# A change to a kernel

A Trainium2 kernel in Tile for eight cores. Each change is traced through the code before it is run; then its result is given, and at the end why.

## The inputs

From the reference program:

~~~python
D_MODEL = 1024
BATCH = 1
SEQ = 1024
DEPTH = 1
N_MIXERS = 2
EXPAND = 2
D_INNER = EXPAND * D_MODEL
SSD_HEAD_DIM = 64
SSD_HEADS = D_INNER // SSD_HEAD_DIM
SSD_GROUPS = 8
SSD_STATE = 128
SSD_CONV = 5
SSD_CHUNK = 128
CONV_DIM = D_INNER + 2 * SSD_GROUPS * SSD_STATE
SSD_IN = D_INNER + CONV_DIM + 2 * SSD_HEADS
POOL_WINDOWS = (2, 4, 8, 16)
POOL_GROUPS = len(POOL_WINDOWS)
POOL_GROUP_DIM = D_INNER // POOL_GROUPS
POOL_IN = 2 * D_INNER
EPS = 1e-6
DT_MIN = 1e-3
DT_MAX = 1e-1
kernel_name = "bidir_ssd_pool_hybrid"
_drawn_inputs = setup_float32
def setup_float32(seed: int = 0) -> dict:
    key = jax.random.key(0)
    ks = jax.random.split(key, 20)
    n_ssd = len(range(0, DEPTH, N_MIXERS))
    n_pool = DEPTH - n_ssd
    f32 = jnp.float32
    x = jax.random.normal(ks[0], (BATCH, SEQ, D_MODEL), f32)
    norm_w = 1.0 + 0.02 * jax.random.normal(ks[1], (DEPTH, D_MODEL), f32)
    ssd_w_in = jax.random.normal(ks[2], (n_ssd, D_MODEL, SSD_IN), f32) * D_MODEL ** -0.5
    ssd_conv_w = jax.random.normal(ks[3], (n_ssd, SSD_CONV, CONV_DIM), f32) * SSD_CONV ** -0.5
    ssd_conv_b = 0.02 * jax.random.normal(ks[4], (n_ssd, CONV_DIM), f32)
    dt0 = jnp.exp(jax.random.uniform(ks[5], (n_ssd, 2, SSD_HEADS), f32,
                                     math.log(DT_MIN), math.log(DT_MAX)))
    ssd_dt_bias = dt0 + jnp.log(-jnp.expm1(-dt0))
    ssd_a_log = jnp.log(jax.random.uniform(ks[6], (n_ssd, 2, SSD_HEADS), f32, 1.0, 16.0))
    ssd_d = 1.0 + 0.1 * jax.random.normal(ks[7], (n_ssd, SSD_HEADS), f32)
    ssd_norm_w = 1.0 + 0.02 * jax.random.normal(ks[8], (n_ssd, D_INNER), f32)
    ssd_w_out = jax.random.normal(ks[9], (n_ssd, D_INNER, D_MODEL), f32) * D_INNER ** -0.5
    pool_w_in = jax.random.normal(ks[10], (n_pool, D_MODEL, POOL_IN), f32) * D_MODEL ** -0.5
    pool_mix_w = jax.random.normal(ks[11], (n_pool, POOL_GROUPS, POOL_GROUP_DIM, POOL_GROUP_DIM),
                                   f32) * POOL_GROUP_DIM ** -0.5
    pool_scale = 1.0 + 0.1 * jax.random.normal(ks[12], (n_pool, D_INNER), f32)
    pool_w_out = jax.random.normal(ks[13], (n_pool, D_INNER, D_MODEL), f32) * D_INNER ** -0.5
    final_norm_w = 1.0 + 0.02 * jax.random.normal(ks[14], (D_MODEL,), f32)
    return {"x": x, "norm_w": norm_w,
            "ssd_w_in": ssd_w_in, "ssd_conv_w": ssd_conv_w, "ssd_conv_b": ssd_conv_b,
            "ssd_dt_bias": ssd_dt_bias, "ssd_a_log": ssd_a_log, "ssd_d": ssd_d,
            "ssd_norm_w": ssd_norm_w, "ssd_w_out": ssd_w_out,
            "pool_w_in": pool_w_in, "pool_mix_w": pool_mix_w, "pool_scale": pool_scale,
            "pool_w_out": pool_w_out, "final_norm_w": final_norm_w}
def setup_float32(seed=0):
    import zlib
    import numpy as np
    out = dict(_drawn_inputs(seed))
    spreads = {}
    factors = {}
    for name, (base, spread) in spreads.items():
        noise = np.random.default_rng([zlib.crc32(name.encode()), seed]).standard_normal(out[name].shape)
        drawn = base * np.exp(spread * noise) if base else spread * noise
        out[name] = __import__('jax').numpy.asarray(drawn.astype(out[name].dtype))
    for name, factor in factors.items():
        out[name] = (out[name] * factor).astype(out[name].dtype)
    return out
def setup_inputs():
    return {k: jnp.asarray(v).astype(jnp.bfloat16) for k, v in setup_float32(0).items()}
~~~

## The kernel

This version passes the check below.

~~~python
from concourse import mybir
import concourse.bass as bass
ALL = ("core_a", "core_b", "hbm")
BF = mybir.dt.bfloat16
F32 = mybir.dt.float32
AF = mybir.ActivationFunctionType
OP = mybir.AluOpType
EPS = 1e-6
GROUPS = [list(range(8))]
def input_shard_spec():
    return {
        "ssd_w_out": (None, None, ALL),
        "ssd_d": (None, ALL),
        "ssd_dt_bias": (None, None, ALL),
        "ssd_a_log": (None, None, ALL),
    }
def kernel(tc, ins, outs):
    nc = tc.nc
    V, G, S, T, SP = nc.vector, nc.gpsimd, nc.scalar, nc.tensor, nc.sync
    x, win, wout = ins["x"], ins["ssd_w_in"], ins["ssd_w_out"]
    convw, convb = ins["ssd_conv_w"], ins["ssd_conv_b"]
    out = outs[0]
    LNEXP = "natural_log_exp_and_others"
    order = [3, 4, 2, 5, 1, 6, 0, 7]
    forder = [0, 7, 1, 6, 2, 5, 3, 4]
    ck = lambda c: slice(128 * c, 128 * c + 128)
    with (
        tc.sbuf_pool(name="const", bufs=1) as cp,
        tc.sbuf_pool(name="big", bufs=1) as bp,
        tc.sbuf_pool(name="work", bufs=3) as wp,
        tc.sbuf_pool(name="rep", bufs=3) as rp,
        tc.sbuf_pool(name="row", bufs=2) as qp,
        tc.psum_pool(name="psA", bufs=5) as pA,
        tc.psum_pool(name="psC", bufs=3) as pC,
        tc.manual_schedule(),
    ):
        ident = cp.tile([128, 128], BF, name="ident")
        masks = cp.tile([128, 2, 128], BF, name="masks")
        smask = cp.tile([128, 2, 128], BF, name="smask")
        ones = cp.tile([128, 128], BF, name="ones")
        epst = cp.tile([128, 1], F32, name="epst")
        nrm = cp.tile([8, 128], BF, name="nrm")
        snrm = cp.tile([16, 128], BF, name="snrm")
        prm = cp.tile([6, 4, 128], BF, name="prm")
        dtb = cp.tile([128, 8], BF, name="dtb")
        alog = cp.tile([128, 8], BF, name="alog")
        drow = cp.tile([128, 4], BF, name="drow")
        xT = bp.tile([128, 8, 1024], BF, name="xT", tag="xT")
        xTn = bp.tile([128, 8, 1024], BF, name="xTn", tag="xTn")
        Wbc = bp.tile([128, 8, 2, 128], BF, name="Wbc", tag="Wbc")
        Wx = bp.tile([128, 8, 256], BF, name="Wx", tag="Wx")
        Wz = bp.tile([128, 8, 256], BF, name="Wz", tag="Wz")
        Wdt64 = bp.tile([128, 8, 2, 32], BF, name="Wdt64")
        Wdt = bp.tile([128, 8, 2, 4], BF, name="Wdt")
        xres = bp.tile([128, 8, 128], BF, name="xres")
        wo = bp.tile([128, 16, 128], BF, name="wo")
        fnw = bp.tile([128, 1024], BF, name="fnw")
        def xload(eng, k):
            eng.dma_start(out=xT[:, k, :], in_=x[0, :, ck(k)], transpose=True)
        V.memset(ones[:], 1.0)
        V.memset(epst[:], EPS)
        def tri(dst, op, pat, mult):
            G.affine_select(out=dst, in_=ones[:], pattern=[[pat, 128]], compare_op=op, fill=0.0,
                            base=0, channel_multiplier=mult)
        wv_ = win[0].rearrange("(k p) c -> p k c", p=128)
        wbc_ = win[0, :, 4096:6144].rearrange("(k p) (b c) -> p k b c", p=128, b=2)
        S.preload_act_table_set(LNEXP)
        for k in range(8):
            xload(SP, k)
        pid_g = G.partition_id()
        G.dma_start(out=nrm[0:8, :], in_=ins["norm_w"][0].rearrange("(k p) -> k p", p=128))
        def wbcload(k0, k1):
            for j in range(2):
                G.dma_start(out=Wbc[:, k0:k1, j], in_=wbc_[:, k0:k1, j, bass.ds(pid_g * 128, 128)])
        wbcload(0, 2)
        tri(ident[:], OP.is_equal, -1, 1)
        wbcload(2, 8)
        G.dma_start(out=Wdt64[:], in_=wv_[:, :, 6144:6208].rearrange("p k (d j) -> p k d j", d=2))
        for q, (o, pt, mu) in enumerate(((OP.is_ge, 1, -1), (OP.is_ge, -1, 1))):
            tri(masks[:, q, :], o, pt, mu)
        for q, (o, pt, mu) in enumerate(((OP.is_gt, -1, 1), (OP.is_gt, 1, -1))):
            tri(smask[:, q, :], o, pt, mu)
        pid_s = SP.partition_id()
        SP.dma_start(out=dtb[:], in_=ins["ssd_dt_bias"][0].flatten().unsqueeze(0).to_broadcast([128, 8]))
        SP.dma_start(out=alog[:], in_=ins["ssd_a_log"][0].flatten().unsqueeze(0).to_broadcast([128, 8]))
        SP.dma_start(out=prm[0:5, 0:2, :], in_=convw[0, :, 2048:4096].rearrange("k (b c) -> k b c", b=2)[:, :, bass.ds(pid_s * 128, 128)])
        SP.dma_start(out=prm[0:5, 2:4, :], in_=convw[0, :, bass.ds(pid_s * 256, 256)].rearrange("k (t p) -> k t p", p=128))
        SP.dma_start(out=prm[5:6, 0:2, :], in_=convb[:, 2048:4096].rearrange("k (b c) -> k b c", b=2)[:, :, bass.ds(pid_s * 128, 128)])
        SP.dma_start(out=prm[5:6, 2:4, :], in_=convb[:, bass.ds(pid_s * 256, 256)].rearrange("k (t p) -> k t p", p=128))
        SP.dma_start(out=drow[:], in_=ins["ssd_d"][:].to_broadcast([128, 4]))
        SP.dma_start(out=snrm[:], in_=ins["ssd_norm_w"][0].rearrange("(k p) -> k p", p=128))
        pre = [bp.tile([128, 1028], BF, name=f"pre{t}") for t in range(4)]
        for t in range(4):
            G.memset(pre[t][:, 0:2], 0.0)
            G.memset(pre[t][:, 1026:1028], 0.0)
        nps = pC.tile([128, 8], BF, name="nps", tag="C")
        T.transpose(nps[:], nrm[:], ident[0:8, 0:8])
        ncol = cp.tile([128, 8], F32, name="ncol")
        V.tensor_copy(ncol[:], nps[:])
        G.tensor_copy(Wdt[:], Wdt64[:, :, :, bass.ds(pid_g * 4, 4)])
        G.dma_start(out=Wx[:], in_=wv_[:, :, bass.ds(pid_g * 256 + 2048, 256)])
        G.dma_start(out=Wz[:], in_=wv_[:, :, bass.ds(pid_g * 256, 256)])
        accBC = [pA.tile([128, 512], F32, name=f"accBC{i}", tag="A") for i in range(4)]
        dtps = pC.tile([128, 8, 8], F32, name="dtps", tag="C")
        ssp = pC.tile([128, 8], F32, name="ssp", tag="C")
        pcol = cp.tile([128, 4, 6], F32, name="pcol")
        pcolb = cp.tile([128, 4, 6], BF, name="pcolb")
        dgw = bp.tile([128, 4, 5, 128], BF, name="dgw", tag="dgw")
        aneg = cp.tile([128, 8], F32, name="aneg")
        sqs = {}
        def dtmm(k):
            for c in range(8):
                T.matmul(dtps[:, c, :], xTn[:, k, ck(c)], Wdt[:, k].rearrange("p a b -> p (a b)"),
                         start=(k == 0 and c == 0), stop=(k == 7), skip_group_check=True)
        def ssmm(k):
            for c in range(8):
                T.matmul(ssp[:, c:c + 1], sqs[k][:, ck(c)], ones[:, 0:1],
                         start=(k == 0 and c == 0), stop=(k == 7), skip_group_check=True)
        for k in range(8):
            sqs[k] = qp.tile([128, 1024], BF, name="sq", tag="sq", bufs=3)
            S.activation(sqs[k][:], xT[:, k, :], AF.Square)
            V.tensor_scalar(xTn[:, k, :], xT[:, k, :], ncol[:, k:k + 1], None, OP.mult)
            for t in range(2):
                for h in range(2):
                    T.matmul(accBC[2 * t + h][:], Wbc[:, k, t, :], xTn[:, k, 512 * h:512 * h + 512],
                             start=(k == 0), stop=(k == 7))
            if k >= 1:
                ssmm(k - 1)
            if k >= 4:
                dtmm(k - 4)
        ssmm(7)
        for k in range(4, 8):
            dtmm(k)
        rl = cp.tile([128, 8], F32, name="rl")
        rlb = cp.tile([128, 8], BF, name="rlb")
        S.activation(rl[:], ssp[:], AF.Ln, scale=1.0 / 1024, bias=epst[:])
        S.activation(rl[:], rl[:], AF.Exp, scale=-0.5)
        V.tensor_copy(rlb[:], rl[:])
        def evac_pre(t, h, ps):
            V.tensor_tensor(pre[t][:, 2 + 512 * h:2 + 512 * h + 512], ps[:], rbc[:, 512 * h:512 * h + 512], OP.mult)
        def xproj(t, h):
            a = pA.tile([128, 512], F32, name="accx", tag="A")
            for k in range(8):
                T.matmul(a[:], Wx[:, k, 128 * t:128 * t + 128], xTn[:, k, 512 * h:512 * h + 512],
                         start=(k == 0), stop=(k == 7))
            return a
        v = cp.tile([128, 8, 8], F32, name="v")
        av = cp.tile([128, 8, 8], F32, name="av")
        dt = cp.tile([128, 8, 8], F32, name="dt")
        dA = cp.tile([128, 8, 8], F32, name="dA")
        ahi = cp.tile([128, 8, 8], BF, name="ahi")
        alo = cp.tile([128, 8, 8], BF, name="alo")
        V.tensor_tensor(v[:], dtps[:], rl[:].unsqueeze(2).to_broadcast([128, 8, 8]), OP.mult)
        V.tensor_tensor(v[:], v[:], dtb[:].unsqueeze(1).to_broadcast([128, 8, 8]), OP.add)
        V.scalar_tensor_tensor(av[:], v[:], -1.0, v[:], OP.mult, OP.max)
        S.activation(av[:], av[:], AF.Exp, scale=-1.0)
        S.activation(av[:], av[:], AF.Ln, bias=1.0)
        S.activation(aneg[:], alog[:], AF.Exp)
        V.tensor_scalar(aneg[:], aneg[:], -1.0, None, OP.mult)
        pps = pC.tile([128, 4, 6], BF, name="pps", tag="C")
        for t in range(4):
            T.transpose(pps[:, t, :], prm[:, t, :], ident[0:6, 0:6])
        ax = {0: xproj(0, 0)}
        rbc = bp.tile([128, 1024], F32, name="rbc")
        for h in range(2):
            rps = pC.tile([128, 4, 128], F32, name="rps", tag="C")
            for j in range(4):
                T.matmul(rps[:, j, :], rlb[:, 4 * h + j:4 * h + j + 1].to_broadcast([128, 128]), ident[:], start=True, stop=True)
            S.copy(rbc[:, 512 * h:512 * h + 512], rps[:].rearrange("p a b -> p (a b)"))
        V.scalar_tensor_tensor(dt[:], v[:], 0.0, av[:], OP.max, OP.add)
        V.tensor_tensor(dA[:], dt[:], aneg[:].unsqueeze(1).to_broadcast([128, 8, 8]), OP.mult)
        V.tensor_copy(ahi[:], dA[:])
        V.tensor_tensor(alo[:], dA[:], ahi[:], OP.subtract)
        V.tensor_copy(pcol[:], pps[:])
        V.tensor_copy(pcolb[:], pps[:])
        scol = cp.tile([128, 16], F32, name="scol")
        res = {}
        Ps = {}
        def re_build(c, eng):
            r = rp.tile([128, 2, 4, 128], BF, name="RE", tag="RE" if eng is G else "REv")
            eng.tensor_tensor(r[:], masks[:].unsqueeze(2).to_broadcast([128, 2, 4, 128]),
                              ahi[:, c, :].rearrange("p (d h) -> p d h", d=2).unsqueeze(3).to_broadcast([128, 2, 4, 128]),
                              OP.mult)
            res[c] = r
        def decay(c):
            r = res[c]
            ep = pC.tile([128, 512], F32, name="ep", tag="C")
            T.matmul(ep[:], smask[:, 0, :], r[:, 0].rearrange("p h l -> p (h l)"), start=True, stop=False)
            T.matmul(ep[:], smask[:, 1, :], r[:, 1].rearrange("p h l -> p (h l)"), start=False, stop=True)
            P = bp.tile([128, 4, 128], BF, name=f"P{c}")
            S.activation(P[:].rearrange("p h l -> p (h l)"), ep[:], AF.Exp)
            Ps[c] = P
        smp = pC.tile([128, 192], F32, name="smp", tag="C")
        sme = cp.tile([128, 192], F32, name="sme")
        wv = cp.tile([128, 8, 4, 4], F32, name="wv")
        decx = bp.tile([128, 6, 8, 64], BF, name="decx")
        xs = {}
        def decays():
            for q, (lt, j0) in enumerate(((masks[:, 0, :], 0), (masks[:, 1, :], 4), (smask[:, 0, :], 0), (smask[:, 1, :], 4))):
                o = smp[:, 32 * q:32 * q + 32].rearrange("p (c h) -> p c h", h=4)
                T.matmul(o, lt, ahi[:, :, j0:j0 + 4], start=True, stop=False)
                T.matmul(o, lt, alo[:, :, j0:j0 + 4], start=False, stop=True)
            dco = smp[:, 128:192].rearrange("p (i j) -> p i j", j=8)
            T.matmul(dco[:, :, 0:4], ones[:], ahi[:, :, 0:4], start=True, stop=False)
            T.matmul(dco[:, :, 0:4], ones[:], alo[:, :, 0:4], start=False, stop=True)
            for i in range(8):
                T.matmul(dco[:, i, 4:8], ones[:], ahi[:, 7 - i, 4:8], start=True, stop=False)
                T.matmul(dco[:, i, 4:8], ones[:], alo[:, 7 - i, 4:8], start=False, stop=True)
            S.activation(sme[:], smp[:], AF.Exp)
        def xs_expand(c):
            w_ = bp.tile([128, 4, 4, 64], BF, name=f"xs{c}")
            G.tensor_copy(w_[:], wv[:, c].unsqueeze(3).to_broadcast([128, 4, 4, 64]))
            xs[c] = w_
        def dec_expand(i):
            G.tensor_copy(decx[:, i - 1], sme[:, 128 + 8 * i:136 + 8 * i].unsqueeze(2).to_broadcast([128, 8, 64]))
        def dgwb(t):
            G.tensor_tensor(dgw[:, t], ident[:].unsqueeze(1).to_broadcast([128, 5, 128]),
                            pcolb[:, t, 0:5].unsqueeze(2).to_broadcast([128, 5, 128]), OP.mult)
        re_build(order[0], G)
        re_build(order[1], V)
        dgwb(0)
        dgwb(1)
        for t in range(2):
            for h in range(2):
                evac_pre(t, h, accBC[2 * t + h])
        re_build(order[2], G)
        ax[1] = xproj(0, 1)
        decays()
        G.tensor_copy(wv[:, :, 0:2, :], dt[:].rearrange("p c (d h) -> p c d h", d=2))
        G.tensor_tensor(wv[:, :, 2:4, :], dt[:].rearrange("p c (d h) -> p c d h", d=2),
                        sme[:, 64:128].rearrange("p (d c h) -> p c d h", d=2, h=4), OP.mult)
        dgwb(2)
        dgwb(3)
        re_build(order[4], G)
        evac_pre(2, 0, ax[0])
        re_build(order[3], V)
        evac_pre(2, 1, ax[1])
        ax[2] = xproj(1, 0)
        decay(order[0])
        decay(order[1])
        ax[3] = xproj(1, 1)
        decay(order[2])
        re_build(order[6], G)
        re_build(order[5], V)
        evac_pre(3, 0, ax[2])
        decay(order[3])
        re_build(order[7], V)
        evac_pre(3, 1, ax[3])
        for i in range(1, 7):
            xs_expand(forder[i - 1])
            dec_expand(i)
        xs_expand(forder[6])
        xs_expand(forder[7])
        act = bp.tile([128, 4, 1024], BF, name="act")
        cpss = {}
        def conv(t, h):
            cps = pA.tile([128, 512], F32, name="cps", tag="A")
            for k in range(5):
                T.matmul(cps[:], dgw[:, t, k, :], pre[t][:, 512 * h + k:512 * h + k + 512],
                         start=(k == 0), stop=(k == 4))
            cpss[t, h] = cps
        def silu(t, h):
            S.activation(act[:, t, 512 * h:512 * h + 512], cpss[t, h][:], AF.Silu, bias=pcol[:, t, 5:6])
        conv(0, 0)
        decay(order[4])
        conv(0, 1)
        decay(order[5])
        conv(1, 0)
        decay(order[6])
        conv(1, 1)
        decay(order[7])
        for t in range(2):
            for h in range(2):
                silu(t, h)
        BT, CT = act[:, 0, :], act[:, 1, :]
        conv(2, 0)
        conv(3, 0)
        Bn = bp.tile([128, 8, 128], BF, name="Bn", tag="Wbc")
        cbs = bp.tile([128, 8, 128], BF, name="cbs")
        cbm = bp.tile([128, 8, 2, 128], BF, name="cbm", tag="dgw2")
        for h in range(2):
            cb = pC.tile([128, 4, 128], F32, name="cb", tag="C")
            for j in range(4):
                T.matmul(cb[:, j, :], BT[:, ck(4 * h + j)], CT[:, ck(4 * h + j)], start=True, stop=True)
            S.copy(cbs[:, 4 * h:4 * h + 4, :], cb[:])
            V.tensor_tensor(cbm[:, 4 * h:4 * h + 4], cbs[:, 4 * h:4 * h + 4, :].unsqueeze(2).to_broadcast([128, 4, 2, 128]),
                            masks[:].unsqueeze(1).to_broadcast([128, 4, 2, 128]), OP.mult)
        silu(2, 0)
        silu(3, 0)
        for h in range(2):
            bps = pC.tile([128, 4, 128], BF, name="bps", tag="C")
            for j in range(4):
                T.transpose(bps[:, j, :], BT[:, ck(4 * h + j)], ident[:])
            S.copy(Bn[:, 4 * h:4 * h + 4, :], bps[:])
        conv(2, 1)
        conv(3, 1)
        silu(2, 1)
        silu(3, 1)
        Drow = drow[:].unsqueeze(2).to_broadcast([128, 4, 64])
        Pm = {}
        def mix(c):
            m = bp.tile([128, 2, 4, 128], BF, name=f"M{c}")
            V.tensor_tensor(m[:], Ps[c][:].unsqueeze(1).to_broadcast([128, 2, 4, 128]),
                            cbm[:, c].unsqueeze(2).to_broadcast([128, 2, 4, 128]), OP.mult)
            Pm[c] = m
        for n in range(4):
            mix(order[n])
        zt = bp.tile([128, 8, 256], BF, name="zt", tag="Wx")
        zps = {}
        def zproj(n):
            zp = pA.tile([128, 2, 256], F32, name="zp", tag="A")
            for j, c in enumerate(order[2 * n:2 * n + 2]):
                for k in range(8):
                    T.matmul(zp[:, j, :], xTn[:, k, ck(c)], Wz[:, k, :], start=(k == 0), stop=(k == 7))
            zps[n] = zp
        def zsilu(n):
            for j, c in enumerate(order[2 * n:2 * n + 2]):
                S.activation(zt[:, c, :], zps[n][:, j, :], AF.Silu, scale=rl[:, c:c + 1])
        xd = bp.tile([128, 8, 4, 64], BF, name="xd")
        def xscale(c):
            xps = pC.tile([128, 2, 128], BF, name="xps", tag="C")
            for t in range(2):
                T.transpose(xps[:, t, :], act[:, 2 + t, ck(c)], ident[:])
            xn = wp.tile([128, 256], BF, name="xn", tag="xn")
            S.copy(xn[:], xps[:].rearrange("p a b -> p (a b)"))
            V.tensor_tensor(
                xs[c][:], xn[:].rearrange("p (h q) -> p h q", h=4).unsqueeze(1).to_broadcast([128, 4, 4, 64]),
                xs[c][:], OP.mult)
            G.tensor_tensor(xd[:, c], xn[:].rearrange("p (h q) -> p h q", h=4), Drow, OP.mult)
        Hs = bp.tile([128, 8, 512], BF, name="Hs")
        def state(i):
            sp = pA.tile([128, 512], F32, name="sp", tag="A")
            T.matmul(sp[:, 0:256], Bn[:, i, :], xs[i][:, 2].rearrange("p h q -> p (h q)"), start=True, stop=True)
            T.matmul(sp[:, 256:512], Bn[:, 7 - i, :], xs[7 - i][:, 3].rearrange("p h q -> p (h q)"), start=True, stop=True)
            if i == 0:
                S.copy(Hs[:, 1, :], sp[:])
            else:
                tmp = wp.tile([128, 512], BF, name="tmp", tag="tmp")
                V.tensor_tensor(tmp[:], Hs[:, i, :], decx[:, i - 1].rearrange("p a b -> p (a b)"), OP.mult)
                V.tensor_tensor(Hs[:, i + 1, :], tmp[:], sp[:], OP.add)
        sps = pC.tile([128, 16], BF, name="sps", tag="C")
        T.transpose(sps[:], snrm[:], ident[0:16, 0:16])
        V.tensor_copy(scol[:], sps[:])
        for n in range(4):
            xscale(forder[2 * n])
            xscale(forder[2 * n + 1])
            zproj(n)
            if n > 0:
                state(n - 1)
            zsilu(n)
        state(3)
        S.preload_act_table_set(LNEXP)
        G.dma_start(out=xres[:], in_=x[0, :, bass.ds(pid_g * 128, 128)].rearrange("(c p) e -> p c e", p=128))
        G.dma_start(out=wo[:], in_=wout[0].rearrange("(k p) e -> p k e", p=128))
        G.dma_start(out=fnw[:], in_=ins["final_norm_w"][:].unsqueeze(0).to_broadcast([128, 1024]))
        G.tensor_tensor(wo[:], wo[:], scol[:].unsqueeze(2).to_broadcast([128, 16, 128]), OP.mult)
        yT = bp.tile([128, 8, 2, 128], BF, name="yT", tag="Wz")
        yA = bp.tile([128, 2, 8, 512], BF, name="yA", tag="xT")
        yB = bp.tile([128, 2, 8, 512], BF, name="yB", tag="xTn")
        hs = bp.tile([128, 8, 128], BF, name="hs")
        hall = [bp.tile([128, 2, 8, 128], BF, name=f"hall{q}") for q in range(4)]
        pieces = [(0, 2), (2, 2), (4, 2), (6, 1), (7, 1)]
        ybuf = [yA[:, 0], yA[:, 1], yB[:, 0], yB[:, 1, :, 0:256], yB[:, 1, :, 256:512]]
        hbuf = [hall[0][:], hall[1][:], hall[2][:], hall[3][:, 0:1], hall[3][:, 1:2]]
        st = {}
        def stA(n):
            c = order[n]
            yo = pA.tile([128, 2, 4, 64], F32, name="yo", tag="A")
            lo, hi = (0 if c > 0 else 1), (2 if c < 7 else 1)
            if c > 0:
                T.matmul(yo[:, 0].rearrange("p h q -> p (h q)"), CT[:, ck(c)], Hs[:, c, 0:256], start=True, stop=True)
            if c < 7:
                T.matmul(yo[:, 1].rearrange("p h q -> p (h q)"), CT[:, ck(c)], Hs[:, 7 - c, 256:512], start=True, stop=True)
            tt = wp.tile([128, 2, 4, 64], BF, name="tt", tag="tt")
            ev = sme[:, 0:64].rearrange("p (d c h) -> p c d h", d=2, h=4)[:, c]
            V.tensor_tensor(tt[:, lo:hi], yo[:, lo:hi], ev[:, lo:hi].unsqueeze(3).to_broadcast([128, hi - lo, 4, 64]), OP.mult)
            yp = pA.tile([128, 256], F32, name="yp", tag="A")
            T.matmul(yp[:], ident[:], xd[:, c].rearrange("p h q -> p (h q)"), start=True, stop=False, skip_group_check=True)
            for d in range(2):
                for h in range(4):
                    T.matmul(yp[:, 64 * h:64 * h + 64], Pm[c][:, d, h, :], xs[c][:, d, h, :],
                             start=False, stop=False, skip_group_check=True)
            st[n] = (tt, yp, lo, hi)
        def stB(n):
            c = order[n]
            tt, yp, lo, hi = st[n]
            for d in range(lo, hi):
                T.matmul(yp[:], ident[:], tt[:, d].rearrange("p h q -> p (h q)"),
                         start=False, stop=(d == hi - 1), skip_group_check=True)
            yg = wp.tile([128, 256], BF, name="yg", tag="yg")
            V.tensor_tensor(yg[:], yp[:], zt[:, c, :], OP.mult)
            ysq = wp.tile([128, 256], BF, name="ysq", tag="ysq")
            ss = wp.tile([128, 1], F32, name="ss", tag="ss")
            S.activation(ysq[:], yg[:], AF.Square, accum_out=ss[:])
            S.activation(ss[:], ss[:], AF.Ln, scale=1.0 / 256, bias=epst[:])
            S.activation(ss[:], ss[:], AF.Exp, scale=-0.5)
            dg = wp.tile([128, 128], BF, name="dg", tag="dg")
            S.activation(dg[:], ident[:], AF.Copy, scale=ss[:])
            st[n] = (yg, dg)
        def stC(n):
            yg, dg = st[n]
            ytp = pC.tile([128, 2, 128], F32, name="ytp", tag="C")
            for t in range(2):
                T.matmul(ytp[:, t, :], yg[:, 128 * t:128 * t + 128], dg[:], start=True, stop=True)
            S.copy(yT[:, n], ytp[:])
        def outp(q):
            n0, m = pieces[q]
            for j in range(m):
                c = order[n0 + j]
                op_ = pC.tile([128, 128], F32, name="op_", tag="C")
                for r in range(8):
                    for t in range(2):
                        T.matmul(op_[:], ybuf[q][:, r, 256 * j + 128 * t:256 * j + 128 * t + 128], wo[:, 2 * r + t, :],
                                 start=(r == 0 and t == 0), stop=(r == 7 and t == 1))
                V.tensor_tensor(hs[:, n0 + j, :], op_[:], xres[:, c, :], OP.add)
        def fin(q):
            n0, m = pieces[q]
            for j in range(m):
                c = order[n0 + j]
                hrow = hbuf[q][:, j].rearrange("p r e -> p (r e)")
                hsq = qp.tile([128, 1024], BF, name="hsq", tag="hsq")
                fs = wp.tile([128, 1], F32, name="fs", tag="fs")
                S.activation(hsq[:], hrow, AF.Square, accum_out=fs[:])
                S.activation(fs[:], fs[:], AF.Ln, scale=1.0 / 1024, bias=epst[:])
                S.activation(fs[:], fs[:], AF.Exp, scale=-0.5)
                ob = qp.tile([128, 1024], BF, name="ob", tag="ob")
                V.tensor_tensor(ob[:], hrow, fnw[:], OP.mult)
                V.tensor_scalar(ob[:], ob[:], fs[:], None, OP.mult)
                SP.dma_start(out=out[0, ck(c), :], in_=ob[:])
        with tc.collective(replica_groups=GROUPS, shared_outs=[yA[:], yB[:]] + [t[:] for t in hall], sems=10) as cc:
            def gather(k, dst, src, pat):
                inc = cc.remote_dma_broadcast_einops(dst, src, remote_sem=cc.sems[k], repeat=pat)
                cc.wait_inc(cc.sems[k], inc, acquire=[dst])
            def gy(q):
                n0, m = pieces[q]
                gather(q, ybuf[q], yT[:, n0:n0 + m].rearrange("p m t l -> p (m t l)"), "R p f -> S p R f")
            def gh(q):
                n0, m = pieces[q]
                gather(5 + q, hbuf[q], hs[:, n0:n0 + m, :], "R p j e -> S p j R e")
            for m in range(10):
                if m < 8:
                    stA(m)
                if 1 <= m < 9:
                    stB(m - 1)
                if m >= 2:
                    stC(m - 2)
                if m in (1, 3, 5):
                    state(4 + m // 2)
                if m in (0, 1, 2, 3):
                    mix(order[4 + m])
                if m in (3, 5, 7):
                    gy((m - 3) // 2)
                if m == 8:
                    gy(3)
                    outp(0)
                    gh(0)
                if m == 9:
                    gy(4)
            outp(1)
            gh(1)
            outp(2)
            gh(2)
            fin(0)
            outp(3)
            gh(3)
            fin(1)
            outp(4)
            gh(4)
            fin(2)
            fin(3)
            fin(4)
~~~

## The check

Each version is built for the chip and then run in the instruction-level simulator with its race detector on. The run must end, and the outputs must be finite and agree with the reference within bounds. A version can fail by a data race, a semaphore race, a deadlock, NaN or inf, wrong values, a read of memory that it has not written, or a refusal by the build. The simulator fills memory that was never written with NaN and refuses most reads of bytes that still belong to an earlier tile. Tile gives a tile its slot at its first write; tiles of one tag take their slots in the order in which the code first writes them, while other ready work may be reordered; a deadlock over slots is found when the kernel is built.

## Change 1, to the kernel above

~~~diff
--- before.py
+++ after.py
@@ -9,7 +9,9 @@
 GROUPS = [list(range(8))]
 def input_shard_spec():
     return {
-        "ssd_w_out": (None, None, ALL),
+        "ssd_w_out": (None, ALL, None),
+        "ssd_norm_w": (None, ALL),
+        "final_norm_w": (ALL,),
         "ssd_d": (None, ALL),
         "ssd_dt_bias": (None, None, ALL),
         "ssd_a_log": (None, None, ALL),
@@ -40,7 +42,7 @@
         ones = cp.tile([128, 128], BF, name="ones")
         epst = cp.tile([128, 1], F32, name="epst")
         nrm = cp.tile([8, 128], BF, name="nrm")
-        snrm = cp.tile([16, 128], BF, name="snrm")
+        snrm = cp.tile([2, 128], BF, name="snrm")
         prm = cp.tile([6, 4, 128], BF, name="prm")
         dtb = cp.tile([128, 8], BF, name="dtb")
         alog = cp.tile([128, 8], BF, name="alog")
@@ -53,8 +55,8 @@
         Wdt64 = bp.tile([128, 8, 2, 32], BF, name="Wdt64")
         Wdt = bp.tile([128, 8, 2, 4], BF, name="Wdt")
         xres = bp.tile([128, 8, 128], BF, name="xres")
-        wo = bp.tile([128, 16, 128], BF, name="wo")
-        fnw = bp.tile([128, 1024], BF, name="fnw")
+        wo = bp.tile([128, 2, 1024], BF, name="wo")
+        fnw = bp.tile([128, 128], BF, name="fnw")
         def xload(eng, k):
             eng.dma_start(out=xT[:, k, :], in_=x[0, :, ck(k)], transpose=True)
         V.memset(ones[:], 1.0)
@@ -74,7 +76,8 @@
                 G.dma_start(out=Wbc[:, k0:k1, j], in_=wbc_[:, k0:k1, j, bass.ds(pid_g * 128, 128)])
         wbcload(0, 2)
         tri(ident[:], OP.is_equal, -1, 1)
-        wbcload(2, 8)
+        for k in range(2, 8, 2):
+            wbcload(k, k + 2)
         G.dma_start(out=Wdt64[:], in_=wv_[:, :, 6144:6208].rearrange("p k (d j) -> p k d j", d=2))
         for q, (o, pt, mu) in enumerate(((OP.is_ge, 1, -1), (OP.is_ge, -1, 1))):
             tri(masks[:, q, :], o, pt, mu)
@@ -89,6 +92,9 @@
         SP.dma_start(out=prm[5:6, 2:4, :], in_=convb[:, bass.ds(pid_s * 256, 256)].rearrange("k (t p) -> k t p", p=128))
         SP.dma_start(out=drow[:], in_=ins["ssd_d"][:].to_broadcast([128, 4]))
         SP.dma_start(out=snrm[:], in_=ins["ssd_norm_w"][0].rearrange("(k p) -> k p", p=128))
+        SP.dma_start(out=fnw[:], in_=ins["final_norm_w"][:].unsqueeze(0).to_broadcast([128, 128]))
+        SP.dma_start(out=wo[:], in_=wout[0].rearrange("(k p) e -> p k e", p=128))
+        SP.dma_start(out=xres[:], in_=x[0, :, bass.ds(pid_s * 128, 128)].rearrange("(c p) e -> p c e", p=128))
         pre = [bp.tile([128, 1028], BF, name=f"pre{t}") for t in range(4)]
         for t in range(4):
             G.memset(pre[t][:, 0:2], 0.0)
@@ -144,6 +150,12 @@
                 T.matmul(a[:], Wx[:, k, 128 * t:128 * t + 128], xTn[:, k, 512 * h:512 * h + 512],
                          start=(k == 0), stop=(k == 7))
             return a
+        rbc = bp.tile([128, 1024], F32, name="rbc")
+        for h in range(2):
+            rps = pC.tile([128, 4, 128], F32, name="rps", tag="C")
+            for j in range(4):
+                T.matmul(rps[:, j, :], rlb[:, 4 * h + j:4 * h + j + 1].to_broadcast([128, 128]), ident[:], start=True, stop=True)
+            (S.copy if h == 0 else V.tensor_copy)(rbc[:, 512 * h:512 * h + 512], rps[:].rearrange("p a b -> p (a b)"))
         v = cp.tile([128, 8, 8], F32, name="v")
         av = cp.tile([128, 8, 8], F32, name="av")
         dt = cp.tile([128, 8, 8], F32, name="dt")
@@ -161,19 +173,13 @@
         for t in range(4):
             T.transpose(pps[:, t, :], prm[:, t, :], ident[0:6, 0:6])
         ax = {0: xproj(0, 0)}
-        rbc = bp.tile([128, 1024], F32, name="rbc")
-        for h in range(2):
-            rps = pC.tile([128, 4, 128], F32, name="rps", tag="C")
-            for j in range(4):
-                T.matmul(rps[:, j, :], rlb[:, 4 * h + j:4 * h + j + 1].to_broadcast([128, 128]), ident[:], start=True, stop=True)
-            S.copy(rbc[:, 512 * h:512 * h + 512], rps[:].rearrange("p a b -> p (a b)"))
         V.scalar_tensor_tensor(dt[:], v[:], 0.0, av[:], OP.max, OP.add)
         V.tensor_tensor(dA[:], dt[:], aneg[:].unsqueeze(1).to_broadcast([128, 8, 8]), OP.mult)
         V.tensor_copy(ahi[:], dA[:])
         V.tensor_tensor(alo[:], dA[:], ahi[:], OP.subtract)
         V.tensor_copy(pcol[:], pps[:])
         V.tensor_copy(pcolb[:], pps[:])
-        scol = cp.tile([128, 16], F32, name="scol")
+        scol = cp.tile([128, 2], F32, name="scol")
         res = {}
         Ps = {}
         def re_build(c, eng):
@@ -216,41 +222,41 @@
         def dgwb(t):
             G.tensor_tensor(dgw[:, t], ident[:].unsqueeze(1).to_broadcast([128, 5, 128]),
                             pcolb[:, t, 0:5].unsqueeze(2).to_broadcast([128, 5, 128]), OP.mult)
-        re_build(order[0], G)
-        re_build(order[1], V)
-        dgwb(0)
-        dgwb(1)
         for t in range(2):
             for h in range(2):
                 evac_pre(t, h, accBC[2 * t + h])
-        re_build(order[2], G)
+        re_build(order[0], G)
+        dgwb(0)
+        re_build(order[1], V)
         ax[1] = xproj(0, 1)
         decays()
+        evac_pre(2, 0, ax[0])
+        re_build(order[3], V)
+        dgwb(1)
+        re_build(order[2], G)
         G.tensor_copy(wv[:, :, 0:2, :], dt[:].rearrange("p c (d h) -> p c d h", d=2))
         G.tensor_tensor(wv[:, :, 2:4, :], dt[:].rearrange("p c (d h) -> p c d h", d=2),
                         sme[:, 64:128].rearrange("p (d c h) -> p c d h", d=2, h=4), OP.mult)
         dgwb(2)
-        dgwb(3)
-        re_build(order[4], G)
-        evac_pre(2, 0, ax[0])
-        re_build(order[3], V)
         evac_pre(2, 1, ax[1])
         ax[2] = xproj(1, 0)
         decay(order[0])
         decay(order[1])
-        ax[3] = xproj(1, 1)
-        decay(order[2])
-        re_build(order[6], G)
         re_build(order[5], V)
         evac_pre(3, 0, ax[2])
+        ax[3] = xproj(1, 1)
+        re_build(order[4], G)
+        dgwb(3)
+        re_build(order[6], V)
         decay(order[3])
+        decay(order[2])
+        evac_pre(3, 1, ax[3])
         re_build(order[7], V)
-        evac_pre(3, 1, ax[3])
+        xs_expand(forder[0])
+        xs_expand(forder[1])
         for i in range(1, 7):
-            xs_expand(forder[i - 1])
             dec_expand(i)
-        xs_expand(forder[6])
-        xs_expand(forder[7])
+            xs_expand(forder[i + 1])
         act = bp.tile([128, 4, 1024], BF, name="act")
         cpss = {}
         def conv(t, h):
@@ -262,13 +268,13 @@
         def silu(t, h):
             S.activation(act[:, t, 512 * h:512 * h + 512], cpss[t, h][:], AF.Silu, bias=pcol[:, t, 5:6])
         conv(0, 0)
+        decay(order[5])
+        conv(0, 1)
         decay(order[4])
-        conv(0, 1)
-        decay(order[5])
         conv(1, 0)
         decay(order[6])
+        decay(order[7])
         conv(1, 1)
-        decay(order[7])
         for t in range(2):
             for h in range(2):
                 silu(t, h)
@@ -303,7 +309,7 @@
             V.tensor_tensor(m[:], Ps[c][:].unsqueeze(1).to_broadcast([128, 2, 4, 128]),
                             cbm[:, c].unsqueeze(2).to_broadcast([128, 2, 4, 128]), OP.mult)
             Pm[c] = m
-        for n in range(4):
+        for n in range(8):
             mix(order[n])
         zt = bp.tile([128, 8, 256], BF, name="zt", tag="Wx")
         zps = {}
@@ -338,8 +344,8 @@
                 tmp = wp.tile([128, 512], BF, name="tmp", tag="tmp")
                 V.tensor_tensor(tmp[:], Hs[:, i, :], decx[:, i - 1].rearrange("p a b -> p (a b)"), OP.mult)
                 V.tensor_tensor(Hs[:, i + 1, :], tmp[:], sp[:], OP.add)
-        sps = pC.tile([128, 16], BF, name="sps", tag="C")
-        T.transpose(sps[:], snrm[:], ident[0:16, 0:16])
+        sps = pC.tile([128, 2], BF, name="sps", tag="C")
+        T.transpose(sps[:], snrm[:], ident[0:2, 0:2])
         V.tensor_copy(scol[:], sps[:])
         for n in range(4):
             xscale(forder[2 * n])
@@ -349,19 +355,16 @@
                 state(n - 1)
             zsilu(n)
         state(3)
+        for t in range(2):
+            V.tensor_scalar(wo[:, t, :], wo[:, t, :], scol[:, t:t + 1], None, OP.mult)
         S.preload_act_table_set(LNEXP)
-        G.dma_start(out=xres[:], in_=x[0, :, bass.ds(pid_g * 128, 128)].rearrange("(c p) e -> p c e", p=128))
-        G.dma_start(out=wo[:], in_=wout[0].rearrange("(k p) e -> p k e", p=128))
-        G.dma_start(out=fnw[:], in_=ins["final_norm_w"][:].unsqueeze(0).to_broadcast([128, 1024]))
-        G.tensor_tensor(wo[:], wo[:], scol[:].unsqueeze(2).to_broadcast([128, 16, 128]), OP.mult)
         yT = bp.tile([128, 8, 2, 128], BF, name="yT", tag="Wz")
-        yA = bp.tile([128, 2, 8, 512], BF, name="yA", tag="xT")
-        yB = bp.tile([128, 2, 8, 512], BF, name="yB", tag="xTn")
-        hs = bp.tile([128, 8, 128], BF, name="hs")
-        hall = [bp.tile([128, 2, 8, 128], BF, name=f"hall{q}") for q in range(4)]
+        part = bp.tile([128, 8, 8, 128], BF, name="part", tag="xTn")
+        recv = bp.tile([128, 8, 8, 128], BF, name="recv", tag="xT")
+        hs = bp.tile([128, 8, 130], BF, name="hs")
+        hall = bp.tile([128, 8, 8, 130], BF, name="hall")
         pieces = [(0, 2), (2, 2), (4, 2), (6, 1), (7, 1)]
-        ybuf = [yA[:, 0], yA[:, 1], yB[:, 0], yB[:, 1, :, 0:256], yB[:, 1, :, 256:512]]
-        hbuf = [hall[0][:], hall[1][:], hall[2][:], hall[3][:, 0:1], hall[3][:, 1:2]]
+        G.memset(hs[:, :, 129:130], 0.0)
         st = {}
         def stA(n):
             c = order[n]
@@ -394,77 +397,86 @@
             S.activation(ysq[:], yg[:], AF.Square, accum_out=ss[:])
             S.activation(ss[:], ss[:], AF.Ln, scale=1.0 / 256, bias=epst[:])
             S.activation(ss[:], ss[:], AF.Exp, scale=-0.5)
-            dg = wp.tile([128, 128], BF, name="dg", tag="dg")
-            S.activation(dg[:], ident[:], AF.Copy, scale=ss[:])
-            st[n] = (yg, dg)
+            st[n] = (yg, ss)
         def stC(n):
-            yg, dg = st[n]
-            ytp = pC.tile([128, 2, 128], F32, name="ytp", tag="C")
+            yg, ss = st[n]
+            ytp = pC.tile([128, 2, 128], BF, name="ytp", tag="C")
             for t in range(2):
-                T.matmul(ytp[:, t, :], yg[:, 128 * t:128 * t + 128], dg[:], start=True, stop=True)
+                T.transpose(ytp[:, t, :], yg[:, 128 * t:128 * t + 128], ident[:])
             S.copy(yT[:, n], ytp[:])
-        def outp(q):
+        def stD(n):
+            yg, ss = st[n]
+            for e in range(2):
+                pp = pA.tile([128, 4, 128], F32, name="pp", tag="A")
+                for t in range(2):
+                    T.matmul(pp[:].rearrange("p r e -> p (r e)"), yT[:, n, t, :], wo[:, t, 512 * e:512 * e + 512], start=(t == 0), stop=(t == 1))
+                if e == 0:
+                    S.activation(part[:, n, 4 * e:4 * e + 4, :], pp[:], AF.Copy, scale=ss[:])
+                else:
+                    V.tensor_scalar(part[:, n, 4 * e:4 * e + 4, :], pp[:], ss[:], None, OP.mult)
+        def hsum(q):
             n0, m = pieces[q]
-            for j in range(m):
-                c = order[n0 + j]
-                op_ = pC.tile([128, 128], F32, name="op_", tag="C")
+            for j in range(n0, n0 + m):
+                c = order[j]
+                hp = pC.tile([128, 128], F32, name="hp", tag="C")
+                T.matmul(hp[:], ident[:], xres[:, c, :], start=True, stop=False)
                 for r in range(8):
-                    for t in range(2):
-                        T.matmul(op_[:], ybuf[q][:, r, 256 * j + 128 * t:256 * j + 128 * t + 128], wo[:, 2 * r + t, :],
-                                 start=(r == 0 and t == 0), stop=(r == 7 and t == 1))
-                V.tensor_tensor(hs[:, n0 + j, :], op_[:], xres[:, c, :], OP.add)
+                    T.matmul(hp[:], ident[:], recv[:, j, r, :], start=False, stop=(r == 7))
+                V.tensor_tensor(hs[:, j, 0:128], hp[:], fnw[:], OP.mult)
+                hsq = wp.tile([128, 128], BF, name="hsq", tag="hsq")
+                S.activation(hsq[:], hp[:], AF.Square, accum_out=hs[:, j, 128:129])
         def fin(q):
             n0, m = pieces[q]
-            for j in range(m):
-                c = order[n0 + j]
-                hrow = hbuf[q][:, j].rearrange("p r e -> p (r e)")
-                hsq = qp.tile([128, 1024], BF, name="hsq", tag="hsq")
+            for j in range(n0, n0 + m):
+                c = order[j]
                 fs = wp.tile([128, 1], F32, name="fs", tag="fs")
-                S.activation(hsq[:], hrow, AF.Square, accum_out=fs[:])
+                V.reduce_sum(fs[:], hall[:, j, :, 128], axis=mybir.AxisListType.X)
                 S.activation(fs[:], fs[:], AF.Ln, scale=1.0 / 1024, bias=epst[:])
                 S.activation(fs[:], fs[:], AF.Exp, scale=-0.5)
-                ob = qp.tile([128, 1024], BF, name="ob", tag="ob")
-                V.tensor_tensor(ob[:], hrow, fnw[:], OP.mult)
-                V.tensor_scalar(ob[:], ob[:], fs[:], None, OP.mult)
-                SP.dma_start(out=out[0, ck(c), :], in_=ob[:])
-        with tc.collective(replica_groups=GROUPS, shared_outs=[yA[:], yB[:]] + [t[:] for t in hall], sems=10) as cc:
-            def gather(k, dst, src, pat):
-                inc = cc.remote_dma_broadcast_einops(dst, src, remote_sem=cc.sems[k], repeat=pat)
-                cc.wait_inc(cc.sems[k], inc, acquire=[dst])
-            def gy(q):
+                ob = bp.tile([128, 8, 128], BF, name=f"ob{c}", tag=f"xs{c}")
+                V.tensor_scalar(ob[:], hall[:, j, :, 0:128], fs[:], None, OP.mult)
+                SP.dma_start(out=out[0, ck(c), :], in_=ob[:].rearrange("p r e -> p (r e)"))
+        with tc.collective(replica_groups=GROUPS, shared_outs=[recv[:], hall[:]], sems=10) as cc:
+            def gp(q):
                 n0, m = pieces[q]
-                gather(q, ybuf[q], yT[:, n0:n0 + m].rearrange("p m t l -> p (m t l)"), "R p f -> S p R f")
+                dst = recv[:, n0:n0 + m]
+                inc = cc.remote_dma_broadcast_einops(dst, part[:, n0:n0 + m], remote_sem=cc.sems[q],
+                                                     rearrange="R p j S e -> S p j R e")
+                cc.wait_inc(cc.sems[q], inc, acquire=[dst])
             def gh(q):
                 n0, m = pieces[q]
-                gather(5 + q, hbuf[q], hs[:, n0:n0 + m, :], "R p j e -> S p j R e")
-            for m in range(10):
+                dst = hall[:, n0:n0 + m]
+                inc = cc.remote_dma_broadcast_einops(dst, hs[:, n0:n0 + m, :], remote_sem=cc.sems[5 + q],
+                                                     repeat="R p j e -> S p j R e")
+                cc.wait_inc(cc.sems[5 + q], inc, acquire=[dst])
+            for m in range(11):
                 if m < 8:
                     stA(m)
                 if 1 <= m < 9:
                     stB(m - 1)
-                if m >= 2:
-                    stC(m - 2)
                 if m in (1, 3, 5):
                     state(4 + m // 2)
-                if m in (0, 1, 2, 3):
-                    mix(order[4 + m])
-                if m in (3, 5, 7):
-                    gy((m - 3) // 2)
-                if m == 8:
-                    gy(3)
-                    outp(0)
+                if 2 <= m < 10:
+                    stC(m - 2)
+                if m >= 3:
+                    stD(m - 3)
+                if m in (4, 6, 8):
+                    gp((m - 4) // 2)
+                if m == 9:
+                    gp(3)
+                    hsum(0)
                     gh(0)
-                if m == 9:
-                    gy(4)
-            outp(1)
+                if m == 10:
+                    gp(4)
+            hsum(1)
             gh(1)
-            outp(2)
+            hsum(2)
             gh(2)
             fin(0)
-            outp(3)
+            hsum(3)
             gh(3)
             fin(1)
-            outp(4)
+            hsum(4)
             gh(4)
             fin(2)
             fin(3)
~~~

### Trace

**Step 1. Inventory, in diff order.**
- Shard spec: `ssd_w_out` is split on rows, `ssd_norm_w` and `final_norm_w` become split.
- Shapes: `snrm` [2,128], `wo` [128,2,1024], `fnw` [128,128], later `scol` [128,2] and `sps` [128,2].
- `wbcload(2, 8)` becomes three loads; `fnw`, `wo`, `xres` move from the G queue to SP, early.
- The `rbc`/`rps` block moves ahead of the `v` operations, and its second copy goes to V (tag "C").
- `re_build`, `dgwb`, `evac_pre`, `decay` and `xs_expand` are reordered; `order[6]` moves to V (tags "RE", "REv").
- All eight `mix` calls come before `zproj`; `wo` is scaled on V.
- `part` (tag xTn), `recv` (tag xT), `hs` 130 wide and one `hall` replace `yA`, `yB` and four `hall` tiles.
- - `stB` drops `dg`; `stC` transposes in BF; `stD`, `hsum`, `gp` and the 11-trip loop are new; `fin` and `gh` get new bodies.

**Step 2. Do the new shards fit their reads?** `ssd_w_out` has 2048/8 = 256 rows, so "(k p) e -> p k e" gives k = 2, matching `wo` [128,2,1024]. `ssd_norm_w` gives 256 = 2×128, matching `snrm`, and `ident[0:2, 0:2]` fits its two partitions. `final_norm_w` gives 128 columns, the columns of `xres` that `pid_s * 128` picks. `scol[:, t:t + 1]` holds the weight of row 128t+p, the row held in `wo[p, t]`. The shapes and indices agree.

**Step 3. Does the moved `rps` starve tag "C"?** Its three slots hold `nps`, `dtps`, `ssp`. `nps` is last read by `V.tensor_copy(ncol[:], nps[:])`, `ssp` by `S.activation(rl[:], ssp[:], AF.Ln...)`; both precede the block. `dtps` is last read by `V.tensor_tensor(v[:], dtps[:]...)`, which now follows V's copy of rps1. If rps1 had to take the `dtps` slot, V would wait on itself. Slots come from a free pool at first write: rps0 and rps1 can take the `nps` and `ssp` slots, both released earlier in the code. `pps` can then take the slot of `rps0` or of `dtps`, both last read earlier in the code. A free pool does not hang here. A small doubt stays.

**Step 4. Can PE, V and G block each other in the reordered front?** V runs rps1 copy, `v`, `dt`, `ahi`, `pcolb`, four evacuations, r1, evac(2,0), r3, evac(2,1), r5, evac(3,0), r6, evac(3,1), r7. PE runs rps, pps, xproj(0,0), xproj(0,1), `decays`, xproj(1,0), decay 0, decay 1, xproj(1,1), decay 3, decay 2. Tag "A" holds four `accBC` and ax0; ax1 needs an evacuated `accBC`, which needs only `rbc`. G's `wv` waits for `sme`, which waits for `decays`, which needs `ahi`, `alo` and masks, nothing later from G. No cycle is found.

**Step 5. Do the RE tiles fit three buffers?** G writes r0, r2, r4: three tiles. V writes r1, r3, r5, r6, r7. r6 is the fourth and needs r1, read by `decay(order[1])`, written earlier. r7 needs r3, read by `decay(order[3])`, which stands before `re_build(order[7], V)`. The later decays 5, 4, 6, 7 all have their `res`. `xs_expand` covers 0, 1, then i+1 = 2..7; no chunk is missed.

**Step 6. Is the projection right?** `yT[:, n, t, :]` is channel by token and `wo[:, t, 512e:...]` is channel by column, so `pp` is token by 512 F32, exactly one 2 KiB bank. The row factor `ss` is applied on evacuation, per token partition; it commutes with the matmul. `ytp` is BF as `yg` is, with even contiguous runs. `S.activation(..., AF.Copy, scale=ss[:])` takes a per-partition pointer.

**Step 7. Does `ss` survive until `stD`?** It has three buffers. In trip 3, `stB(2)` writes the third `ss` and `stD(0)` reads the first. In trip 4, `stB(3)` needs the first slot, released by `stD(0)` in trip 3. In trip 8, `stB(7)` takes the slot of n=4, read by `stD(4)` in trip 7. The lifetimes just fit. `yg` dies one trip earlier.

**Step 8. Do five "A" banks suffice in the loop?** Trip 3 writes yo3, yp3, sp, pp, pp. Five first writes back from its second `pp` stands yp2, which `stB(2)` reads in trip 3 before `stD(0)`. In trip 7, with four tiles, the first `pp` stands five after yp6, read by `stB(6)` earlier in that trip. Trip 10 has only two `pp`. Each reused bank has a reader earlier in the code.

**Step 9. Are the exchanges ordered and complete?** `gp(0)` in trip 4 follows `stD(1)`; `gp(1)` in trip 6 follows `stD(3)`; `gp(2)` in trip 8 follows `stD(5)`; `gp(3)` in trip 9 follows `stD(6)`; `gp(4)` in trip 10 follows `stD(7)`. "R p j S e -> S p j R e" sends column block S of each rank to core S, filed under R; `hsum` sums r = 0..7. Semaphores 0–4 and 5–9 are used once each, within `sems=10`. Each wait names its `dst`, and slices of `recv` and `hall` are disjoint in j. The library's own code behind the collective calls is not printed. Before peers write `recv`, `xT` must be dead on every core; `shared_outs` names `recv`, but its handshake is not printed.

**Step 10. Are all sent bytes of `hs` written?** Columns 0:128 by V, 128 by S's `accum_out`, 129 by `G.memset`. S and V both read the `hp` bank, and a collision between reads is an error too per the Trainium skill's PSUM page. Tile orders two engines on one bank of a tensor, so they do not overlap.

**Step 11. Is a BF16 `accum_out` legal?** `accum_out=hs[:, j, 128:129]` is bf16, where the other accumulators are F32. The Trainium skill's page on ScalarE activation tables says the accumulator adds fp32 results and the instruction takes bf16 or fp32 operands; so only the final value is rounded. Whether the builder's low-precision check covers this output is not printed. Numerically, eight partial sums each off by at most about 2^-9 shift the norm by about 0.1 percent.

**Step 12. Is the final norm right?** `hs` is h times `fnw`, while the square comes from `hp` before the weight. `V.reduce_sum` adds eight values at step 130 into F32 `fs`, then 1/1024 and the −0.5 power. `ob` is 1024 bf16, the size of `xs{c}`, whose last reader is `stA` for that chunk, before `fin`. `fin(3)` and `fin(4)` follow `gh(3)` and `gh(4)`.

**Step 13. Remaining places.** `part` reuses `xTn` after the last `zproj`; `yT` reuses `Wz` likewise. The early `mix` calls need `Ps` and `cbm`, all issued before. `hall` grows 256 bytes, `hs` 32, while `fnw` shrinks by 1792 and the old `ob` and `hsq` buffers go, so space falls.

**Step 14. Weighing.** No certain fault was found. Possible ones are a builder refusal of the bf16 `accum_out`, then slot starvation at rps1. The riskiest new access is the peers' write into `recv` over `xT`; `shared_outs=[recv[:], hall[:]]` with `acquire=[dst]` closes it as far as printed. The version is expected to pass.

Verdict before the run: it passes the check (chance of passing: 77 in 100).

### Result

The version was refused by the build.

~~~text
ValueError: Not accumulating in float32! This might be a precision bug. Fix or silence `with nc.allow_low_precision(reason=...):`
~~~

## Trying a fix

Step 11 found this fault. "Not accumulating in float32!" fits `accum_out=hs[:, j, 128:129]`, whose tile `hs` is BF, against F32 `ss` in `stB`. The message names no line. A repair supplies an F32 accumulator and stores its finished sum in column 128; `fs` is already F32.

~~~diff
--- before.py
+++ after.py
@@ -425,5 +425,7 @@
                 V.tensor_tensor(hs[:, j, 0:128], hp[:], fnw[:], OP.mult)
                 hsq = wp.tile([128, 128], BF, name="hsq", tag="hsq")
-                S.activation(hsq[:], hp[:], AF.Square, accum_out=hs[:, j, 128:129])
+                hss = wp.tile([128, 1], F32, name="hss", tag="hss")
+                S.activation(hsq[:], hp[:], AF.Square, accum_out=hss[:])
+                S.copy(hs[:, j, 128:129], hss[:])
         def fin(q):
             n0, m = pieces[q]
~~~

The 128 squares now accumulate in F32, and a separate copy rounds the finished sum to BF for sending, so the refusal should go. The new tag costs three [128, 1] F32 buffers, and each is read by the next S instruction, so it cannot starve. Column 128 is still written before `gh(q)`. The remaining risks are faults the refusal hid: the `rps` slots, the new push pattern, or `recv` over `xT`. The rounding of the eight sums is small. Chance of passing: 82 in 100.

The patched version passed the check.

The pass confirms that the refusal is gone and that no second fault in the check was hidden behind it. The patched version was not run on a chip. The squares did not begin to accumulate in F32 with the patch: by the ScalarE tables page that step 11 cites, the engine's accumulator adds fp32 results in both versions, and only the declared output changed. The patch therefore meets the builder's rule and quiets its check, but it does not make the sum that is sent more precise. It adds one small S copy per chunk, and column 128 still travels as one rounded BF value. No other printed accumulation output needs mending.

## Why change 1 failed

The builder's rule, as its message gives it, is that an accumulation must be in float32 unless it stands inside `nc.allow_low_precision`. It concerns the declared output, not how the engine adds. Before the change, the final norm wrote its accumulated squares to `fs`, an F32 tile, so it met the rule. The change moved that sum into a buffer that is also sent to peers.

On a chip. The build refuses this version, so no program exists and nothing reaches a chip.

The trace in hindsight. Step 11 reached the right line and failed to follow it to the verdict. Against the bf16 output it set the ScalarE tables page, which says how the engine adds, and a 0.1 percent estimate. Neither bears on a builder check of the output's dtype. The estimate was a fair one for the values: the patched version still sends a bf16 sum and agrees with the reference. Step 14 then ranked this refusal first and still forecast a pass.

Step 3 kept a doubt about the `rps` slots; the patched version keeps that order and passes.

Three side claims were false without touching the verdict. Step 8 counted banks by rotation, and by that count `yp4` stands five first writes after `yp3`, which `stB(3)` reads only later in trip 4; the banks suffice because a slot already released can be taken, and the patched version keeps this loop. Step 12 named `stA` as the last reader of every `xs{c}`; for chunks 1 to 6 it is `state(4)`, `state(5)` or `state(6)`, which still precede `fin`. Step 14 counted `acquire=[dst]` toward the peers' write over `xT`; it only makes this core's later accesses of `dst` wait for the count and holds back no peer.

To carry over. When a change points the `accum_out` of an `S.activation` at an existing buffer, look up that buffer's declared dtype; a target that is not float32, such as this bf16 one, is refused by the builder outside `nc.allow_low_precision`, whatever precision the engine adds in.
